# Dependency-free filler matmuls on the tensor engine: in the front section wherever the projection plan leaves a fill point empty, and at the start of the back section

A Trainium2 kernel in raw Bass, reviewed for correctness before it was run.

## The reference

~~~python
import jax, jax.numpy as jnp
from jax import lax
import numpy as np
D_MODEL = 1024
BATCH = 1
SEQ = 512
DEPTH = 1
N_META = 16
SB_BLOCK = 128
PAD = SB_BLOCK - N_META
SB_HEADS = 8
SB_HEAD_DIM = 64
SB_WIDTH = SB_HEADS * SB_HEAD_DIM
DN_HEADS = 8
DN_HEAD_DIM = 64
DN_WIDTH = DN_HEADS * DN_HEAD_DIM
DN_CONV = 4
DN_CHUNK = 64
PEER_HEADS = 8
PEER_N_KEYS = 128
PEER_N_EXPERTS = PEER_N_KEYS * PEER_N_KEYS
PEER_QUERY_DIM = 256
PEER_HALF = PEER_QUERY_DIM // 2
PEER_TOPK = 16
PEER_TOKEN_BLOCK = 256
EPS = 1e-6
IN_SPLITS = [SB_WIDTH, SB_WIDTH, SB_WIDTH, 3 * DN_WIDTH, DN_WIDTH, DN_HEADS, DN_HEADS, D_MODEL, D_MODEL]
IN_COLS = sum(IN_SPLITS)
kernel_name = "hybrid_stickbreak_gdn_peer_block"
def rms_norm(x, g):
    xf = x.astype(jnp.float32)
    y = xf * lax.rsqrt(jnp.mean(xf * xf, axis=-1, keepdims=True) + EPS)
    return (y * g.astype(jnp.float32)).astype(x.dtype)
def l2_norm(x):
    xf = x.astype(jnp.float32)
    return (xf * lax.rsqrt(jnp.sum(xf * xf, axis=-1, keepdims=True) + EPS)).astype(x.dtype)
def causal_depthwise_conv(x, w):
    K, C = w.shape
    return lax.conv_general_dilated(
        x, w[:, None, :].astype(x.dtype), window_strides=(1,), padding=[(K - 1, 0)],
        dimension_numbers=("NWC", "WIO", "NWC"), feature_group_count=C)
def stick_breaking_attention(q, k, v, key_valid):
    B, H, Lp, d = q.shape
    nb = Lp // SB_BLOCK
    scale = d ** -0.5
    qb = q.reshape(B, H, nb, SB_BLOCK, d).transpose(2, 0, 1, 3, 4)
    kpos = jnp.arange(Lp)
    def one_block(args):
        q_blk, i = args
        t = i * SB_BLOCK + jnp.arange(SB_BLOCK)
        z = jnp.einsum("bhqd,bhkd->bhqk", q_blk, k).astype(jnp.float32) * scale
        visible = (kpos[None, :] < t[:, None]) & key_valid[None, :]
        log_beta = jax.nn.log_sigmoid(z)
        log_one_minus = jnp.where(visible, jax.nn.log_sigmoid(-z), 0.0)
        log_remaining = lax.cumsum(log_one_minus, axis=3, reverse=True) - log_one_minus
        a = jnp.where(visible, jnp.exp(log_beta + log_remaining), 0.0)
        return jnp.einsum("bhqk,bhkd->bhqd", a.astype(v.dtype), v)
    out = lax.map(one_block, (qb, jnp.arange(nb)))
    return out.transpose(1, 2, 0, 3, 4).reshape(B, H, Lp, d)
def gated_delta_rule_chunked(q, k, v, beta, g):
    out_dtype = v.dtype
    f32 = jnp.float32
    B, H, Lp, dk = q.shape
    dv = v.shape[-1]
    C = DN_CHUNK
    n = Lp // C
    def chunk(a):
        return a.astype(f32).reshape(B, H, n, C, *a.shape[3:])
    q = chunk(q) * (dk ** -0.5)
    k, v, beta = chunk(k), chunk(v), chunk(beta)
    g = jnp.cumsum(chunk(g), axis=-1)
    idx = jnp.arange(C)
    lower_incl = idx[:, None] >= idx[None, :]
    strict_lower = idx[:, None] > idx[None, :]
    decay = jnp.exp(jnp.where(lower_incl, g[..., :, None] - g[..., None, :], -jnp.inf))
    k_beta = k * beta[..., None]
    v_beta = v * beta[..., None]
    m = jnp.where(strict_lower, jnp.einsum("bhncd,bhnsd->bhncs", k_beta, k) * decay, 0.0)
    eye = jnp.eye(C, dtype=f32)
    t_inv = lax.linalg.triangular_solve(eye + m, jnp.broadcast_to(eye, m.shape),
                                        left_side=True, lower=True, unit_diagonal=True)
    u = jnp.einsum("bhncs,bhnsd->bhncd", t_inv, v_beta)
    w = jnp.einsum("bhncs,bhnsd->bhncd", t_inv, k_beta * jnp.exp(g)[..., None])
    attn_intra = jnp.einsum("bhncd,bhnsd->bhncs", q, k) * decay
    q_decay = q * jnp.exp(g)[..., None]
    k_tail = k * jnp.exp(g[..., -1:] - g)[..., None]
    g_last = jnp.exp(g[..., -1])
    def step(S, inp):
        u_i, w_i, a_i, qd_i, kt_i, gl_i = inp
        v_new = u_i - jnp.einsum("bhcd,bhde->bhce", w_i, S)
        o = jnp.einsum("bhcd,bhde->bhce", qd_i, S) + jnp.einsum("bhcs,bhse->bhce", a_i, v_new)
        S = S * gl_i[..., None, None] + jnp.einsum("bhcd,bhce->bhde", kt_i, v_new)
        return S, o
    xs = (jnp.moveaxis(u, 2, 0), jnp.moveaxis(w, 2, 0), jnp.moveaxis(attn_intra, 2, 0),
          jnp.moveaxis(q_decay, 2, 0), jnp.moveaxis(k_tail, 2, 0), jnp.moveaxis(g_last, 2, 0))
    S0 = jnp.zeros((B, H, dk, dv), f32)
    _, o = lax.scan(step, S0, xs)
    return jnp.moveaxis(o, 0, 2).reshape(B, H, Lp, dv).astype(out_dtype)
def peer_ffn(h, w_q, sub_keys, u_tab, v_tab):
    B, L, D = h.shape
    T = B * L
    hf = h.reshape(T, D)
    q = (hf @ w_q).reshape(T, PEER_HEADS, 2, PEER_HALF)
    s = jnp.einsum("thpc,pkc->thpk", q, sub_keys.astype(q.dtype)).astype(jnp.float32)
    s1, i1 = lax.top_k(s[:, :, 0], PEER_TOPK)
    s2, i2 = lax.top_k(s[:, :, 1], PEER_TOPK)
    cand_s = (s1[..., :, None] + s2[..., None, :]).reshape(T, PEER_HEADS, PEER_TOPK * PEER_TOPK)
    cand_i = (i1[..., :, None] * PEER_N_KEYS + i2[..., None, :]).reshape(T, PEER_HEADS, PEER_TOPK * PEER_TOPK)
    top_s, pos = lax.top_k(cand_s, PEER_TOPK)
    expert_idx = jnp.take_along_axis(cand_i, pos, axis=-1)
    gate = jax.nn.softmax(top_s, axis=-1)
    HK = PEER_HEADS * PEER_TOPK
    nblk = -(-T // PEER_TOKEN_BLOCK)
    pad = nblk * PEER_TOKEN_BLOCK - T
    hp = jnp.pad(hf, ((0, pad), (0, 0))).reshape(nblk, PEER_TOKEN_BLOCK, D)
    ip = jnp.pad(expert_idx.reshape(T, HK), ((0, pad), (0, 0))).reshape(nblk, PEER_TOKEN_BLOCK, HK)
    gp = jnp.pad(gate.reshape(T, HK).astype(h.dtype), ((0, pad), (0, 0))).reshape(nblk, PEER_TOKEN_BLOCK, HK)
    def one_block(args):
        xb, ib, gb = args
        u = u_tab[ib]
        act = jax.nn.gelu(jnp.einsum("td,ted->te", xb, u), approximate=False)
        return jnp.einsum("te,ted->td", act * gb, v_tab[ib])
    y = lax.map(one_block, (hp, ip, gp)).reshape(nblk * PEER_TOKEN_BLOCK, D)[:T]
    return y.reshape(B, L, D)
def hybrid_layer(h, norm1_g, w_in, sb_q_norm_g, sb_k_norm_g, dn_conv_w, dn_a_log, dn_dt_bias,
                 dn_out_norm_g, w_sb_out, w_dn_out, w_o, norm2_g, peer_w_q, peer_sub_keys, peer_u, peer_v):
    B, L, D = h.shape
    f32 = jnp.float32
    xn = rms_norm(h, norm1_g)
    proj = xn @ w_in
    cuts = [int(c) for c in np.cumsum(IN_SPLITS)[:-1]]
    sb_q, sb_k, sb_v, dn_qkv, dn_z, dn_b, dn_a, gate_sb, gate_dn = jnp.split(proj, cuts, axis=-1)
    def heads(t, n_heads):
        return t.reshape(B, L, n_heads, -1).transpose(0, 2, 1, 3)
    def pad4(t):
        return jnp.pad(t, ((0, 0), (0, 0), (PAD, 0), (0, 0)))
    def pad3(t):
        return jnp.pad(t, ((0, 0), (0, 0), (PAD, 0)))
    q = rms_norm(heads(sb_q, SB_HEADS), sb_q_norm_g)
    k = rms_norm(heads(sb_k, SB_HEADS), sb_k_norm_g)
    v = heads(sb_v, SB_HEADS)
    key_valid = jnp.arange(L + PAD) >= PAD
    o_sb = stick_breaking_attention(pad4(q), pad4(k), pad4(v), key_valid)[:, :, PAD:]
    o_sb = o_sb.transpose(0, 2, 1, 3).reshape(B, L, SB_WIDTH)
    qkv = jax.nn.silu(causal_depthwise_conv(dn_qkv, dn_conv_w))
    dq, dk, dv = jnp.split(qkv, 3, axis=-1)
    dq = l2_norm(heads(dq, DN_HEADS))
    dk = l2_norm(heads(dk, DN_HEADS))
    dv = heads(dv, DN_HEADS)
    beta = jax.nn.sigmoid(dn_b.astype(f32)).transpose(0, 2, 1)
    g = (-jnp.exp(dn_a_log.astype(f32)) *
         jax.nn.softplus(dn_a.astype(f32) + dn_dt_bias.astype(f32))).transpose(0, 2, 1)
    o_dn = gated_delta_rule_chunked(pad4(dq), pad4(dk), pad4(dv), pad3(beta), pad3(g))[:, :, PAD:]
    o_dn = rms_norm(o_dn.transpose(0, 2, 1, 3), dn_out_norm_g) * jax.nn.silu(
        dn_z.reshape(B, L, DN_HEADS, DN_HEAD_DIM))
    o_dn = o_dn.reshape(B, L, DN_WIDTH)
    mix = jax.nn.sigmoid(gate_sb) * (o_sb @ w_sb_out) + jax.nn.sigmoid(gate_dn) * (o_dn @ w_dn_out)
    h = h + mix @ w_o
    h = h + peer_ffn(rms_norm(h, norm2_g), peer_w_q, peer_sub_keys, peer_u, peer_v)
    return h
def setup_inputs(seed: int = 0) -> dict:
    key = jax.random.key(seed)
    ks = jax.random.split(key, 20)
    f32 = jnp.float32
    def nrm(k, shape, s):
        return jax.random.normal(k, shape, f32) * s
    dt = jnp.exp(jax.random.uniform(ks[8], (DEPTH, DN_HEADS), f32, np.log(1e-3), np.log(1e-1)))
    return {
        "x": nrm(ks[0], (BATCH, SEQ, D_MODEL), 1.0),
        "meta_tokens": nrm(ks[1], (N_META, D_MODEL), 1.0),
        "norm1_g": 1.0 + nrm(ks[2], (DEPTH, D_MODEL), 0.02),
        "w_in": nrm(ks[3], (DEPTH, D_MODEL, IN_COLS), D_MODEL ** -0.5),
        "sb_q_norm_g": 1.0 + nrm(ks[4], (DEPTH, SB_HEAD_DIM), 0.02),
        "sb_k_norm_g": 1.0 + nrm(ks[5], (DEPTH, SB_HEAD_DIM), 0.02),
        "dn_conv_w": nrm(ks[6], (DEPTH, DN_CONV, 3 * DN_WIDTH), DN_CONV ** -0.5),
        "dn_a_log": jnp.log(jax.random.uniform(ks[7], (DEPTH, DN_HEADS), f32, 1.0, 16.0)),
        "dn_dt_bias": dt + jnp.log(-jnp.expm1(-dt)),
        "dn_out_norm_g": 1.0 + nrm(ks[9], (DEPTH, DN_HEAD_DIM), 0.02),
        "w_sb_out": nrm(ks[10], (DEPTH, SB_WIDTH, D_MODEL), SB_WIDTH ** -0.5),
        "w_dn_out": nrm(ks[11], (DEPTH, DN_WIDTH, D_MODEL), DN_WIDTH ** -0.5),
        "w_o": nrm(ks[12], (DEPTH, D_MODEL, D_MODEL), D_MODEL ** -0.5),
        "norm2_g": 1.0 + nrm(ks[13], (DEPTH, D_MODEL), 0.02),
        "peer_w_q": nrm(ks[14], (DEPTH, D_MODEL, PEER_HEADS * PEER_QUERY_DIM), D_MODEL ** -0.5),
        "peer_sub_keys": nrm(ks[15], (DEPTH, 2, PEER_N_KEYS, PEER_HALF), PEER_HALF ** -0.5),
        "peer_u": nrm(ks[16], (DEPTH, PEER_N_EXPERTS, D_MODEL), D_MODEL ** -0.5),
        "peer_v": nrm(ks[17], (DEPTH, PEER_N_EXPERTS, D_MODEL), 0.5),
    }
def reference(x, meta_tokens, norm1_g, w_in, sb_q_norm_g, sb_k_norm_g, dn_conv_w, dn_a_log, dn_dt_bias,
              dn_out_norm_g, w_sb_out, w_dn_out, w_o, norm2_g, peer_w_q, peer_sub_keys, peer_u, peer_v):
    B = x.shape[0]
    meta = jnp.broadcast_to(meta_tokens.astype(x.dtype)[None], (B, N_META, x.shape[-1]))
    h = jnp.concatenate([meta, x], axis=1)
    for l in range(DEPTH):
        h = hybrid_layer(h, norm1_g[l], w_in[l], sb_q_norm_g[l], sb_k_norm_g[l], dn_conv_w[l],
                         dn_a_log[l], dn_dt_bias[l], dn_out_norm_g[l], w_sb_out[l], w_dn_out[l], w_o[l],
                         norm2_g[l], peer_w_q[l], peer_sub_keys[l], peer_u[l], peer_v[l])
    return h[:, N_META:]
_drawn_inputs = setup_inputs
def setup_inputs(seed=0):
    import zlib
    import numpy as np
    out = dict(_drawn_inputs(seed))
    spreads = {}
    factors = {'sb_q_norm_g': 4.344, 'sb_k_norm_g': 4.16, 'dn_out_norm_g': 2.833}
    for name, (base, spread) in spreads.items():
        noise = np.random.default_rng([zlib.crc32(name.encode()), seed]).standard_normal(out[name].shape)
        drawn = base * np.exp(spread * noise) if base else spread * noise
        out[name] = __import__('jax').numpy.asarray(drawn.astype(out[name].dtype))
    for name, factor in factors.items():
        out[name] = (out[name] * factor).astype(out[name].dtype)
    return out
~~~

## The kernel before

This version passed the check below.

Parts that the change does not touch are left out, as marked.

~~~python
import itertools
import math
from contextlib import ExitStack
import concourse.bass as bass
from concourse import mybir
ALU = mybir.AluOpType
ACT = mybir.ActivationFunctionType
F32 = mybir.dt.float32
F32R = mybir.dt.float32r
F16 = mybir.dt.float16
U32 = mybir.dt.uint32
AX_X = mybir.AxisListType.X
P = 128
D = 1024
DC = D // P
META = 16
SEQ = 512
TOK = META + SEQ
NT = SEQ // P
HEADS = 8
HD = 64
PAIRS = HEADS // 2
EPS = 1e-6
KEYS = 128
TOPK = 16
HK = HEADS * TOPK
LEVELS = 7
def tile_rows(n):
    return META if n == 0 else P
def tile_cols(n):
    return (0, META) if n == 0 else (META + (n - 1) * P, META + n * P)
def both(ap, count):
    p, w = ap.shape
    return ap.rearrange("p (a w) -> p a w", a=1).broadcast_to([p, count, w])
class Turn:
    def __init__(self, eng, sem):
        self.eng, self.sem, self.base, self.count = eng, sem, 0, 0
    def __call__(self, instruction):
        self.count += 1
        instruction.then_inc(self.sem, 1)
    def wait(self):
        self.eng.wait_ge(self.sem, self.base + self.count)
    def then(self, instruction):
        self(instruction)
        self.wait()
def products(nc, out, stationary, moving, first, last):
    (sh, sl), (mh, ml) = stationary, moving
    nc.tensor.matmul(out, sh, mh, start=first, stop=False)
    nc.tensor.matmul(out, sh, ml, start=False, stop=False)
    return nc.tensor.matmul(out, sl, mh, start=False, stop=last)
def constants(nc, ctx, c):
    sb = c["sb"]
    for name in ("ones", "ident", "tri", "blocks", "strict"):
        c[name] = sb(ctx, name, [P, P])
    for name in ("negones", "neglow"):
        with ExitStack() as raw:
            c[name] = sb(raw, name, [P, P])
        c[name + "_r"] = sb(ctx, name + "_r", [P, P], F32R)
    c["ident_r"], c["hide"] = sb(ctx, "ident_r", [P, P], F32R), sb(ctx, "hide", [P, P], F32R)
    c["iota"] = sb(ctx, "iota", [P, 2 * P], F16)
    c["iotaf"] = sb(ctx, "iotaf", [P, TOPK])
    c["eps"] = sb(ctx, "eps", [P, 1])
    c["gains"] = sb(ctx, "gains", [P, DC])
    c["small"] = sb(ctx, "small", [P, 28])
FRONT_RING = 3
MID = TOK // 2
GATES = 2 * DC
PROJ_ROWS = {"k": 0, "dq": 1, "dk": 2, "dv": 3}
PAIR_CHUNKS = ("dq", "dk", "dv", "z", "k", "q")
FIRST = len(PAIR_CHUNKS)
GATES_PER_PAIR = (3, 3, 3, 7)
def chunk_list():
    chunks = [(kind, 0) for kind in PAIR_CHUNKS]
    gate = 0
    for i in range(PAIRS):
        chunks += [("gate", gate + g) for g in range(GATES_PER_PAIR[i])]
        gate += GATES_PER_PAIR[i]
        if i + 1 < PAIRS:
            chunks += [(kind, i + 1) for kind in PAIR_CHUNKS]
    assert gate == GATES
    return chunks
CHUNKS = chunk_list()
def chunk_banks(j):
    if CHUNKS[j][0] in PROJ_ROWS:
        if j >= FIRST and CHUNKS[j][0] == "dq":
            return (0, 1)
        return (4, 5) if j < FIRST and j % 2 else (6, 7)
    return (6 + j % 2,)
def last_in_banks(j):
    return max([b for b in range(j) if set(chunk_banks(b)) & set(chunk_banks(j))], default=None)
ATT = [(e, kb) for e in range(2) for kb in range(NT, -1, -1)]
DIAG = [x for x in ATT if x[1] > 0]
LEVEL_TILES = [(l, n) for l in range(LEVELS) for n in range(NT + 1) if n > 0 or l < 4]
STEP_TILES = [x for x in LEVEL_TILES if x[0] > 0]
MASKED_TILES = [x for x in STEP_TILES if x[0] < LEVELS - 1]
UNITS = [("z", 0), ("z", 1), ("soft", 0)]
for _a in range(len(ATT)):
    UNITS += [("products" if _a % 2 else "level", _a // 2 + 1), ("cum", _a)]
    UNITS += [("z", _a + 2)] if _a + 2 < len(ATT) else []
    UNITS += [("soft", _a + 1)] if _a + 1 < len(ATT) else []
UNITS += [("level", 6), ("pv", 0), ("pv", 1), ("products", 6)]
A_OFF = {4: 0, 3: 128, 2: 384, 1: 768, 0: 1280}
A_COLS = 1792
def first_query(kb):
    return max(kb - 1, 0) * P
class Plan:
    def __init__(self):
        room = [("start", 8), ("sums", 4), ("grow1", 3), ("sums2", 4), ("grow2", 3), ("grow3", 3), ("grow4", 3),
                ("turned", 6)]
        room += [(("kk", n), 2) for n in range(NT + 1)] + [("inverse0", 4)]
        for u, (unit, a) in enumerate(UNITS):
            room += [(("level", a), 2)] if unit == "level" else []
            room += [(("unit", u), 1 if unit == "cum" and UNITS[u + 1][0] == "z" else 0)]
        room += [("wt", 4)]
        room += [(("chain", n, s), 4) for n in range(NT + 1) for s in range(2)] + [("onorm", 2), ("end", 4)]
        self.steps, self.round, self.split, self.take = {}, {}, {}, {}
        quota = [FIRST + sum(GATES_PER_PAIR[:i + 1]) + FIRST * min(i + 1, PAIRS - 1) for i in range(PAIRS)]
        order = [(i, name, count) for i in range(PAIRS) for name, count in room]
        j, k, ended = FIRST, 0, {b: -2 for b in range(FIRST)}
        for at, (i, name, count) in enumerate(order):
            if name == "end":
                count = 8 * len(CHUNKS)
            while count and j < quota[i]:
                before = last_in_banks(j)
                if k == 0 and before is not None and ended[before] + 2 > at and not (
                        name == "end" and ended[before] + 1 == at):
                    break
                n = min(count, DC - k)
                self.steps.setdefault((i, name), []).append((j, k, k + n))
                if k < DC // 2 <= k + n:
                    half_at = at
                    if j + 2 < len(CHUNKS):
                        self.round.setdefault((i, name), []).append(j + 2)
                k, count = k + n, count - n
                if k == DC:
                    ended[j] = at
                    if j + 2 < len(CHUNKS):
                        later = at + 1 if half_at == at and name != "end" else at
                        self.split.setdefault(order[later][:2], []).append(j + 2)
                    if name == "end":
                        self.take.setdefault((i, name), []).append(j)
                    else:
# ... lines 143 to 146 left out
META_BANK = {1: 5, 3: 4}
CONVOLVED_AT = {"wt": (0, 6), 0: (6, 7), 1: (7, 9), 2: (9, 11), 3: (11, 12)}
PLAN = Plan()
def front(nc, c, ap, gates_dram, mixed_dram, rows_dram):
    with ExitStack() as own:
        sb = lambda name, shape, dt=F32: c["sb"](own, name, shape, dt)
        sem = lambda name: own.enter_context(nc.semaphore(name))
# ... lines 154 to 212 left out
        yp, ys0 = sb("y", [P, NT + 1, 2, 2, HD // 2]), sb("y_meta", [P, 2, META])
        wt = egr
        dead = decays[:, :, :, :, :].rearrange("p n e w t -> p (n e w t)")
        az = dead[:, 0:2 * SEQ].rearrange("p (s t) -> p s t", t=SEQ)
        vns = dead[:, 2 * SEQ:2 * SEQ + (NT + 1) * P].rearrange("p (n t) -> p n t", t=P)
        bank = own.enter_context(nc.psum_tensor("psB", [P, 8, 512], F32))
# ... lines 219 to 228 left out
        S = {name: sem(name) for name in names}
# ... lines 230 to 238 left out
        small = c["small"]
        gq, gk, gdn = small[:, 16:17], small[:, 17:18], small[:, 18:19]
        a_log, dt_bias = small[:, 0:8], small[:, 8:16]
        g, beta, G, neg_beta_exp, tail, last_g = (scalars[:, k, :, :] for k in range(6))
        PER = dict(convolved=3, blocks_ready=5, silued=3, squares=4, norm_sums=4, logs=4, roots=4,
                   qk_ready=1, transposed=1, kv_ready=1, decay_arg=5, decay_beta=5,
                   row_exp=1, decay_exp=5, decay_masked=5, kk=5, kk_used=5, first_level=5, qd_ready=1,
                   level_ready=len(MASKED_TILES), xt_ready=5, x_transposed=5, x_ready=5, y_ready=len(STEP_TILES),
                   y_copied=len(STEP_TILES), x_products=len(STEP_TILES), x_updated=len(STEP_TILES), wt_ready=1,
                   wt_copied=1, v_new_ready=5, v_new_copied=5, o_ready=1, state_product=4, state_ready=4, o_copied=1,
                   o_squared=1, o_sum=1, o_log=1, o_root=1, z_ready=1, z_scores=10, z_ln=10, z_soft=10,
                   soft_split=10, later_summed=8, later_high=8, later_ready=8, cumulated=10, att_exp=10, att_out=1, att_stored=1,
                   o_normed=1, o_final=1, state_blank=1, att_inputs=1, state_decayed=1)
        inc = lambda ins, name, by=1: ins.then_inc(S[name], by)
        def waiter(eng, i):
            def wait(name, k):
                eng.wait_ge(S[name], i * PER[name] + k)
            return wait
        def kk_bank(n):
            return 4 if n % 2 else 2
        def y_bank(t):
            return 2 if t % 2 else 4
        def v_bank(n):
            return 5 if n % 2 else 2
        def half_cols(ap, a, odd):
            lead = " ".join("pqr"[:len(ap.shape) - 1])
            ap = ap.rearrange(f"{lead} (k two b) -> {lead} k two b", two=2, b=1 << a)
            return ap[:, :, odd, :] if len(lead) == 1 else ap[:, :, :, odd, :]
        halves = [slice(0, HD), slice(HD, P)]
        flat = lambda ap: ap.rearrange("p a b -> p (a b)")
        def slot(n, w, r):
            return x0[0:r, n, 0, :, 0:r] if w == 0 else xt[0:r, n, :, 0:r]
        def last_level(l, n):
            return l == LEVELS - 1 or (n == 0 and l == 3)
        def pair_scalar(kind, i, rows, n):
            return scalars[0:rows, kind, n, 2 * i:2 * i + 2]
        def split_at(places, part, i, name):
            for j in places.get((i, name), ()):
                part(j)
        @block.sync
        def _(sp):
            def load(j):
                kind, i = CHUNKS[j]
                if j >= FRONT_RING:
                    sp.wait_ge(S["w_used"], j - FRONT_RING + 1)
                source = {"k": ("w_full", i), "dq": ("w_full", PAIRS + i), "dk": ("w_full", 2 * PAIRS + i),
                          "dv": ("w_full", 3 * PAIRS + i), "q": ("w_xonly", i), "z": ("w_xonly", PAIRS + i),
                          "gate": ("w_xonly", 2 * PAIRS + i)}[kind]
                sp.dma_start(ring[:, j % FRONT_RING, :, :], ap[source[0]][source[1]]).then_inc(
                    w_loaded[j % FRONT_RING], 16)
            def store_gate(j):
                g_no = CHUNKS[j][1]
                sp.wait_ge(S["w_taken"], j + 1)
                sp.dma_start(gates_dram[g_no], gate_out[:, g_no % 2, :]).then_inc(gate_stored[g_no % 2], 16)
            def store_mixed(i):
                sp.wait_ge(S["att_stored"], i + 1)
                sp.dma_start(mixed_dram[i], att_sb[:, :]).then_inc(mixed_stored[0], 16)
                sp.wait_ge(S["o_final"], i + 1)
                sp.dma_start(mixed_dram[i + PAIRS], os_[:, :]).then_inc(mixed_stored[1], 16)
            for k in range(DC):
                sp.dma_start(x[:, k, :], ap["xT"][k]).then_inc(x_loaded[k], 16)
                if k == 0:
                    sp.dma_start(c["gains"][:, :], ap["gain1"]).then_inc(smalls, 16)
                sp.dma_start(wv[:, k, :], ap["w_vba"][k]).then_inc(v_loaded[k], 16)
                if k == 0:
                    sp.dma_start(c["small"][:, :], ap["small"]).then_inc(smalls, 16)
                    sp.dma_start(c["conv_w"][:, :, :, :], ap["conv_w"]).then_inc(smalls, 16)
            stored = 0
            for j in range(len(CHUNKS)):
                load(j)
                if j >= 4 and CHUNKS[j - 4][0] == "gate":
                    store_gate(j - 4)
                if stored < PAIRS - 1 and j >= FIRST and PLAN.pair_of_end[j - FRONT_RING] > stored:
                    store_mixed(stored)
                    stored += 1
            for j in range(len(CHUNKS) - 4, len(CHUNKS)):
                store_gate(j)
            store_mixed(PAIRS - 1)
            for s in range(2):
                sp.wait_ge(gate_stored[s], 16 * GATES // 2)
                sp.wait_ge(mixed_stored[s], 16 * PAIRS)
        @block.gpsimd
        def _(pool):
# ... lines 322 to 329 left out
            def select(ap_, compare, fill, base, pattern, channel):
                return pool.affine_select(out=ap_, in_=ap_, compare_op=compare, fill=fill, base=base, pattern=pattern,
                                          channel_multiplier=channel)
            turn(select(c["ident"][:, :], ALU.not_equal, 1.0, 0, [[-1, P]], 1))
# ... lines 334 to 356 left out
            def load_rows(i):
# ... lines 358 to 361 left out
                source = rows_dram[:, 2 * i:2 * i + 2, :].rearrange("k (a e) t -> a k e t", a=1)
                pool.dma_start(rows_all[:, :, :, :], source.broadcast_to([P, 2, 2, TOK])).then_inc(rows_loaded, 16)
            pool.wait_ge(S["rows_copied"], 1)
            for n in range(NT + 1):
# ... lines 366 to 370 left out
            for i in range(PAIRS):
                wait = waiter(pool, i)
                for n in range(NT + 1):
# ... lines 374 to 376 left out
                    inc(nc.gpsimd.affine_select(out=part, in_=part, compare_op=ALU.is_ge, fill=0.0, base=0,
                                                pattern=[[0, 2], [1, r]], channel_multiplier=-1), "decay_masked")
                def level(l):
                    for n in range(NT + 1):
                        if (l, n) not in LEVEL_TILES:
# ... lines 382 to 600 left out
        def _(dve):
# ... lines 602 to 715 left out
            for i in range(PAIRS):
# ... lines 717 to 819 left out
                for u, (unit, a) in enumerate(UNITS):
# ... lines 821 to 843 left out
                    elif unit == "soft":
# ... lines 845 to 847 left out
                        if a >= 2:
                            wait("cumulated", a - 1)
                            wait("later_ready", len([x for x in ATT[:a - 1] if x[1] > 0]))
                        for part in (sp_, soft_h):
                            last = nc.vector.scalar_tensor_tensor(out=part[0:r, a % 2, q0:], in0=bank[0:r, a % 2, q0:],
# ... lines 853 to 862 left out
                    at("unit", u)
                wait("x_updated", len(STEP_TILES))
                for e in range(2):
                    last = nc.vector.memset(bank[e * HD:(e + 1) * HD, 3, (1 - e) * HD:(2 - e) * HD], 0.0)
                inc(last, "state_blank")
                at("wt")
                wait("later_ready", len(DIAG))
                convolve_next(i, "wt")
                for n in range(NT + 1):
# ... lines 872 to 881 left out
                    convolve_next(i, n)
                    at("chain", n, 1)
                wait("o_ready", 1)
                if i:
                    dve.wait_ge(mixed_stored[1], 16 * i)
                inc(nc.vector.tensor_copy(os_[:, :], bank[:, 1, :]), "o_copied")
                at("onorm")
                wait("o_root", 1)
                inc(nc.vector.scalar_tensor_tensor(out=os_[:, :], in0=os_[:, :], scalar=gdn, in1=rt[:, 0, 0:SEQ],
# ... lines 891 to 893 left out
                inc(nc.vector.tensor_tensor(os_[:, :], os_[:, :], zs[:, :], ALU.mult), "o_final")
                at("end")
                wait("o_final", 1)
                inc(nc.vector.nop(), "pair_done")
        @block.tensor
        def _(pe):
            mm = nc.tensor.matmul
            def step(j, k):
                r, banks = j % FRONT_RING, chunk_banks(j)
                if k == 0:
# ... lines 904 to 906 left out
                    before = last_in_banks(j)
                    if before is not None:
                        pe.wait_ge(S["w_taken"], before + 1)
                w = (ring_h[:, r, k, :], ring_l[:, r, k, :])
                if len(banks) == 2:
                    for s, b in enumerate(banks):
                        t = slice(s * MID, (s + 1) * MID)
                        last = products(nc, bank[:, b, 0:MID], w, (xh[:, k, t], xl[:, k, t]), k == 0, k == DC - 1)
                else:
                    last = products(nc, bank[:, banks[0], :], w, (xh[:, k, META:], xl[:, k, META:]), k == 0, k == DC - 1)
                if k == DC - 1:
                    inc(last, "w_used")
            def v_step(t, n, k):
                lo_col = 0 if n == 0 else tile_cols(n)[0]
                tokens = tuple(part[:, k, lo_col:lo_col + P] for part in (xh, xl))
                for s in range(2):
                    cols = slice(s * MID, (s + 1) * MID)
# ... lines 924 to 935 left out
                        mm(bank[:, 6, 32 + n:33 + n], sq_sum[:, lo_col:lo_col + P], c["ones"][:, 0:1], start=True,
                           stop=True)
                    mm(bank[:, 6, 0:META], c["ones"][:, :], sq_sum[:, 0:META], start=True, stop=True)
                    inc(mm(bank[:, 7, :], c["ones"][:, :], sq_sum[:, META:], start=True, stop=True), "sums_done")
                for t, n in enumerate((1, 2, 3)):
                    v_step(t, n, k)
            for t, n in ((3, 4), (4, 0)):
                pe.wait_ge(S["v_first"], t - 2)
                pe.wait_ge(S["v_second"], t - 2)
                for k in range(DC):
                    v_step(t, n, k)
            pe.wait_ge(S["norm_roots"], 2)
            for k in range(DC):
                step(0, k)
            pe.wait_ge(S["v_first"], 3)
            pe.wait_ge(S["v_second"], 3)
            for k in range(DC):
                step(1, k)
            pe.wait_ge(S["v_first"], NT)
            pe.wait_ge(S["g_ready"], 1)
            mm(bank[:, 0, 0:40], c["tri"][:, :], g, start=True, stop=True)
            mm(bank[:, 1, 0:8], c["ones"][0:META, :], scalars[0:META, 0, 0, :], start=True, stop=True)
            inc(mm(bank[:, 1, 8:40], c["ones"][:, :], scalars[:, 0, 1:, :], start=True, stop=True), "G_done")
            for j in range(2, FIRST):
                for k in range(DC):
                    step(j, k)
                if j == 3:
                    pe.wait_ge(S["exps_done"], 1)
                    for at, kind in enumerate((2, 1)):
                        last = nc.tensor.transpose(bank[0:40, 0, at * P:(at + 1) * P], scalars[:, kind, :, :].rearrange(
                            "p n h -> p (n h)"), c["ident"][:, :])
                    inc(last, "rows_turned")
            for i in range(PAIRS):
                wait = waiter(pe, i)
                half = lambda e: slice(e * HD, (e + 1) * HD)
                def fill(*name):
                    for j, k0, k1 in PLAN.steps.get((i, name[0] if len(name) == 1 else name), ()):
                        for k in range(k0, k1):
                            step(j, k)
                def square_sums(s):
                    wait("squares", s + 1)
                    last = mm(bank[:, s, :], c["blocks"][:, :], sq[:, s, META:], start=True, stop=True)
                    if s % 2:
                        last = mm(bank[:, META_BANK[s], 0:META], c["blocks"][:, :], sq[:, s, 0:META], start=True, stop=True)
                    inc(last, "norm_sums")
                fill("start")
                for s in range(4):
                    square_sums(s)
                fill("sums")
                fill("grow1")
                fill("sums2")
                for n in range(2, NT + 1):
                    fill(f"grow{n}")
                wait("qk_ready", 1)
                wait("logs", 4)
                wait("silued", 3)
                for n in range(1, NT + 1):
                    lo, hi = tile_cols(n)
                    nc.tensor.transpose(bank[:, 4, (n - 1) * P:n * P], kq[:, n, 0, :], c["ident"][:, :])
                    nc.tensor.transpose(bank[:, 2, (n - 1) * P:n * P], act_[:, 2, lo:hi], c["ident"][:, :])
                nc.tensor.transpose(bank[0:META, 5, 0:P], kq[:, 0, 0, 0:META], c["ident"][:, :])
                inc(nc.tensor.transpose(bank[0:META, 5, P:2 * P], act_[:, 2, 0:META], c["ident"][:, :]), "transposed")
                fill("turned")
                wait("kv_ready", 1)
                for n in range(NT + 1):
                    r, w = tile_rows(n), 2 if n else 1
                    if n >= 2:
                        wait("kk_used", n - 1)
                    for e in range(2):
                        last = mm(bank[0:r, kk_bank(n) + e, 0:w * r].rearrange("p (w c) -> p w c", w=w),
                                  kq[half(e), n, 0, 0:r], kq[half(e), n, 0:w, 0:r], start=True, stop=True)
                    inc(last, "kk")
                    fill("kk", n)
                for n in range(NT + 1):
                    r = tile_rows(n)
                    if n >= 2:
                        wait("x_ready", n - 1)
                    wait("xt_ready", n + 1)
                    for e in range(2):
                        last = nc.tensor.transpose(bank[0:r, y_bank(n), e * r:(e + 1) * r], xt[0:r, n, e, 0:r],
                                                   c["ident"][0:r, 0:r])
                    inc(last, "x_transposed")
                fill("inverse0")
                for u, (unit, a) in enumerate(UNITS):
                    tiles = [n for n in range(NT + 1) if (a, n) in STEP_TILES]
                    if unit == "level":
                        for n in tiles:
                            t, r = STEP_TILES.index((a, n)), tile_rows(n)
# ... lines 1024 to 1037 left out
                            elif a < LEVELS - 1:
                                for b in range(2):
                                    nc.tensor.transpose(bank[:, y_bank(t), (1 + b) * P:(2 + b) * P], flat(x0[:, n, b, :, :]),
                                                        c["ident"][:, :])
                                last = mm(y.rearrange("p (k h) -> p k h", h=1 << a), flat(ml[:, a % 2, n, :, :]),
# ... lines 1043 to 1053 left out
                            if n == tiles[1]:
                                fill("level", a)
                    elif unit == "products":
                        for n in tiles:
                            t, r = STEP_TILES.index((a, n)), tile_rows(n)
# ... lines 1059 to 1062 left out
                            for e in range(2 if n == 0 else 0):
                                blocks = lambda w: made[0:r, (2 * w + e) * r // 2:(2 * w + e + 1) * r // 2].rearrange(
                                    "p (k b) -> p k b", b=1 << a)
                                if not last_level(a, n):
                                    mm(blocks(0), xt[0:r, n, e, 0:r], half_cols(ys0[0:r, e, :], a, 0), start=True, stop=True)
                                last = mm(blocks(1), ys0[0:r, e, :], half_cols(xt[0:r, n, e, 0:r], a, 1), start=True,
# ... lines 1069 to 1111 left out
                    elif unit == "pv":
                        if a == 0:
                            wait("att_exp", len(ATT))
                        for kb in range(2) if a == 0 else range(2, NT + 1):
                            r, q0 = tile_rows(kb), first_query(kb)
# ... lines 1117 to 1121 left out
                    fill("unit", u)
                wait("x_updated", len(STEP_TILES))
                for n in range(1, NT + 1):
                    for e in range(2):
# ... lines 1126 to 1172 left out
FEW = P
TILE_DOTS = 25
ROUTE_DOTS = (NT - 1) * TILE_DOTS
FIRST_DOTS = P
MANY = SEQ - FEW
GATE_TOKENS = 8
ROUTED_AT = (13, 33, 53, 73)
CORNERS = ((0, 1, 16), (1, 2, 8), (3, 4, 4), (7, 8, 2), (15, 1, 1))
CANDS = sum(a * b for _, a, b in CORNERS)
PAIRS_A = ROUTED_AT[-1] + 1
PAIRS_B = MANY // GATE_TOKENS
BLOCK = 64
PER_BLOCK = BLOCK // GATE_TOKENS
BLOCKS = -(-MANY // BLOCK)
KEPT = 2
STORED = (BLOCKS - KEPT) * BLOCK
GATE_CHUNKS = 4
QUAD, QUADS = 4, 4
ROW_PARTS = 4
STORES = [len(range(b, BLOCKS - KEPT, 2)) for b in range(2)]
HALF_ROWS = KEYS * BLOCK
ROW_BANK = 0
TURN_BANK = 2
ROUTE_BANKS = (3, 4, 5)
GELU_AT = 1
MIX, OUT, QUERY, U, V = 0, DC, 2 * DC, 4 * DC, 4 * DC + KEYS
def back(nc, c, ap, mix_gates, mixed, acts_dram, gates_dram, out):
    R = 4
    N = KEYS
    u_rows, v_dram = ap["peer_u_rows"], ap["peer_v"]
    with ExitStack() as own:
        sb = lambda name, shape, dt=F32: c["sb"](own, name, shape, dt)
        sem = lambda name: own.enter_context(nc.semaphore(name))
# ... lines 1206 to 1268 left out
        ps = own.enter_context(nc.psum_tensor("psE", [P, 8, 512], F32))
# ... lines 1270 to 1296 left out
        S = {n: sem("e_" + n) for n in names}
# ... lines 1298 to 1372 left out
        def _(act):
# ... lines 1374 to 1391 left out
            def normed_row(k):
                act.wait_ge(S["x_normed"], k + 1)
                nc.scalar.activation(xh[:, k, :], normed[:, k % 2, FEW:], ACT.Copy).then_inc(S["x_hi"], 1)
            def store_scores(q):
                act.wait_ge(S["scored"], q + 1)
                nc.scalar.activation(scores[:, :, q, :], ps[:, 4 + q % 2, :].rearrange("p (t k) -> p t k", k=KEYS),
                                     ACT.Copy).then_inc(S["score_stored"], 1)
            def gelu(j):
                act.wait_ge(S["chunk_used"], U + j + 1)
                if j >= R:
                    act.wait_ge(acts_stored[j % R], 16 * (j // R))
                nc.scalar.activation(acts[:, j % R, :], ps[:, 6 + j % 2, 0:MANY], ACT.Gelu).then_inc(S["gelu_done"], 1)
            def exponents(i):
                act.wait_ge(S["shifted"], i + 1)
# ... lines 1406 to 1513 left out
        def _(dve):
# ... lines 1515 to 1536 left out
            def residual(m):
                dve.wait_ge(S["chunk_used"], OUT + m + 1)
                dve.wait_ge(x_loaded[m % 2], 16 * (m // 2 + 1))
                v.tensor_tensor(h[:, m, :], x[:, m % 2, :], ps[:, 4 + m % 2, :], ALU.add).then_inc(S["h_ready"], 1)
                if 2 <= m:
                    sum_squares(m - 1)
# ... lines 1543 to 1561 left out
            def take_query(q):
                dve.wait_ge(S["chunk_used"], QUERY + q + 1)
                if q >= 2:
                    dve.wait_ge(S["scored"], q - 1)
                v.tensor_tensor(query[:, q % 2, :], ps[:, 2 + q % 2, :], rstd[:, :], ALU.mult).then_inc(S["query_ready"], 1)
            few = itertools.count()
            gaps = itertools.count()
# ... lines 1569 to 1574 left out
            def step(last):
                nonlocal count
                count += 1
                last.then_inc(S["route_steps"], 1)
                dve.wait_ge(S["route_steps"], count)
            def best(values, found, index, lo8, middle, end):
                for x, o in zip(values, found):
                    last = v.max(o[:, lo8:lo8 + 8], x)
# ... lines 1583 to 1756 left out
            dve.wait_ge(S["lo_done"], U + PAIRS_A + 3)
            for p in range(PAIRS_B):
                one_hot(p)
                if p >= 2:
                    few_next()
                low(U + PAIRS_A + 3 + p)
            trailing = FIRST_DOTS - ROUTE_DOTS - (PAIRS_B - 2)
            rest = N - PAIRS_A - 3 - PAIRS_B
            for k in range(rest):
                for _ in range(k * trailing // rest, (k + 1) * trailing // rest):
                    few_next()
                low(U + N - rest + k)
            low(V)
            low(V + 1)
            weigh(0)
            weigh(1)
            low(V + 2)
            low_w(0)
            for j in range(N):
                if j + 2 < N:
                    weigh(j + 2)
                if j + 1 < N:
                    low_w(j + 1)
                if j + 3 < N:
                    low(V + j + 3)
                if j == GELU_AT + 2:
                    few_weigh()
                for _ in range(few_upto(j - 1) if j else FIRST_DOTS, few_upto(j)):
                    few_next()
            for m in range(DC):
                dve.wait_ge(S["y_done"], m + 1)
                v.tensor_tensor(h[:, m, :], h[:, m, :], ps[:, m, :], ALU.add).then_inc(S["y_added"], 1)
        @block.tensor
        def _(pe):
            def split_weights(s):
                return lambda k: tuple(part[:, s % R, k * P:(k + 1) * P] for part in (wh, wl))
            def mix(m):
                w = split_weights(MIX + m)
                pe.wait_ge(S["lo_done"], MIX + m + 1)
                if m >= 2:
                    pe.wait_ge(S["gate_used"], m - 1)
                for k in range(DC):
                    if m == 0:
                        pe.wait_ge(S["mixed_lo"], k + 1)
                    last = products(nc, ps[:, 2 * (m % 2) + k // 4, :], w(k), (oh[:, k, :], ol[:, k, :]), k % 4 == 0,
                                    k % 4 == 3)
                last.then_inc(S["chunk_used"], 1)
            def project_out(m):
                w = split_weights(OUT + m)
                pe.wait_ge(S["lo_done"], OUT + m + 1)
                if m >= 2:
                    pe.wait_ge(S["h_ready"], m - 1)
                for k in range(DC):
                    if m == 0:
                        pe.wait_ge(S["mix_lo"], k + 1)
                    last = products(nc, ps[:, 4 + m % 2, :], w(k), (mh_[:, k, :], ml_[:, k, :]), k == 0, k == DC - 1)
                last.then_inc(S["chunk_used"], 1)
            def project_query(q):
                w = split_weights(QUERY + q)
                pe.wait_ge(S["lo_done"], QUERY + q + 1)
                if q == 0:
                    pe.wait_ge(S["h_summed"], DC - 2)
                    nc.tensor.matmul(ps[:, 0, :], c["ones"][:, :], sq_sum[:, :], start=True, stop=False)
                if q >= 2:
                    pe.wait_ge(S["query_ready"], q - 1)
                for k in range(DC):
                    if q == 0:
                        pe.wait_ge(S["hg_lo"], k + 1)
                    last = products(nc, ps[:, 2 + q % 2, :], w(k), (oh[:, k, :], ol[:, k, :]), k == 0, k == DC - 1)
                    if q == 0 and k == 3:
                        pe.wait_ge(S["h_squared"], DC)
                        nc.tensor.matmul(ps[:, 0, :], c["ones"][:, :], sq[:, (DC - 1) % 2, :], start=False,
                                         stop=True).then_inc(S["squares_done"], 1)
                last.then_inc(S["chunk_used"], 1)
            def score(q):
# ... lines 1832 to 1834 left out
                for t in range(NT):
                    last = nc.tensor.matmul(ps[:, 4 + q % 2, t * P:(t + 1) * P], query[:, q % 2, t * P:(t + 1) * P],
                                            keys[:, q % 2, :], start=True, stop=True)
                last.then_inc(S["scored"], 1)
            def turn_rows(k):
                pe.wait_ge(S["x_normed"], k + 1)
                nc.tensor.matmul(ps[:, ROW_BANK + k // 4, (k % 4) * P:(k % 4 + 1) * P], normed[:, k % 2, 0:FEW],
                                 c["ident"][:, :], start=True, stop=True).then_inc(S["rows_turned"], 1)
            def activations(j):
# ... lines 1844 to 1848 left out
                for k in range(DC):
                    cols = slice(k * P, (k + 1) * P)
                    last = products(nc, ps[:, 6 + j % 2, 0:MANY], (wh[:, j % R, cols], wl[:, j % R, cols]),
                                    (xh[:, k, :], xl[:, k, :]), k == 0, k == DC - 1)
                last.then_inc(S["chunk_used"], 1)
            def turn(i):
# ... lines 1855 to 1857 left out
                for k in range(3):
                    last = nc.tensor.transpose(ps[:, TURN_BANK, k * P:(k + 1) * P], picked[:, k, :], c["ident"][:, :])
                last.then_inc(S["turned"], 1)
            def gates(p):
                pe.wait_ge(S["hot_ready"], 2 * p + 2)
                pe.wait_ge(S["values_ready"], p + 1)
                for g in range(2):
                    if p >= 1:
                        pe.wait_ge(S["gates_moved"], 2 * p - 1 + g)
                    for q in range(4):
                        t = g * 4 + q
                        o = ps[:, 4 + g, q * KEYS:(q + 1) * KEYS]
                        of = lambda hot: hot[:, p % 2, t // 2, :, t % 2]
                        nc.tensor.matmul(o, of(first), of(high), start=True, stop=False)
                        last = nc.tensor.matmul(o, of(first), of(low16), start=False, stop=True)
                    last.then_inc(S["gates_made"], 1)
            def outputs(j):
# ... lines 1875 to 1913 left out
def build(nc, ap, out):
    gates = nc.dram_tensor("mix_gates", (2 * DC, P, SEQ), F32).ap()
    head_rows = nc.dram_tensor("head_rows", (2, HEADS, TOK), F32).ap()
    mixed = nc.dram_tensor("mixed_heads", (DC, P, SEQ), F32).ap()
    gate_rows = nc.dram_tensor("expert_gates", (KEYS, BLOCKS - KEPT, KEYS, BLOCK), F32).ap()
    acts = nc.dram_tensor("expert_acts", (KEYS // QUAD, KEYS, QUAD, MANY), F32).ap()
    with ExitStack() as ctx:
        c = {"sb": lambda own, name, shape, dt=F32: own.enter_context(nc.sbuf_tensor(name, shape, dt))}
        c["dma_sem"] = lambda name: ctx.enter_context(nc.semaphore(name))
# ... lines 1923 to 1965 left out
def kernel(**inputs):
# ... lines 1967 to 1971 left out
    ap = {name[3:]: nc.dram_tensor(name, a.shape, F32, kind="ExternalInput").ap() for name, a in arrays.items()}
    out = nc.dram_tensor("out", (DC, P, SEQ), F32, kind="ExternalOutput").ap()
# ... lines 1974 to 1978 left out
~~~

## The change

The tensor engine's clock drops when it sits idle, so the change gives it throwaway products to run while it would otherwise wait. In the front section, `fill` issues a number of them chosen by `idle_at` wherever `PLAN.steps` has no projection work. These fall mostly in the last pair, whose projections run out early, and at `onorm` in every pair. The back section opens with ten identity products that cover its first weight loads. All of them write PSUM bank 7, which also serves projection chunks in the front and expert activations later in the back, and nothing reads their results.

~~~diff
--- before.py
+++ after.py
@@ -47,8 +47,11 @@
     (sh, sl), (mh, ml) = stationary, moving
     nc.tensor.matmul(out, sh, mh, start=first, stop=False)
     nc.tensor.matmul(out, sh, ml, start=False, stop=False)
     return nc.tensor.matmul(out, sl, mh, start=False, stop=last)
+def idle_products(nc, out, stationary, moving, count):
+    for _ in range(count):
+        nc.tensor.matmul(out, stationary, moving, start=True, stop=True)
 def constants(nc, ctx, c):
     sb = c["sb"]
     for name in ("ones", "ident", "tri", "blocks", "strict"):
         c[name] = sb(ctx, name, [P, P])
@@ -271,8 +274,20 @@
         def last_level(l, n):
             return l == LEVELS - 1 or (n == 0 and l == 3)
         def pair_scalar(kind, i, rows, n):
             return scalars[0:rows, kind, n, 2 * i:2 * i + 2]
+        def idle_at(i, name):
+            if name == "onorm":
+                return 5
+            if i + 1 < PAIRS:
+                return 0
+            if name in ("wt", "end"):
+                return 4 if name == "wt" else 12
+            if name[0] == "level":
+                return 3
+            if name[0] == "unit":
+                return 2 if UNITS[name[1]][0] == "cum" else 0
+            return 2 - (name[2] == 0) if name[0] == "chain" else 0
         def split_at(places, part, i, name):
             for j in places.get((i, name), ()):
                 part(j)
         @block.sync
@@ -968,11 +983,14 @@
             for i in range(PAIRS):
                 wait = waiter(pe, i)
                 half = lambda e: slice(e * HD, (e + 1) * HD)
                 def fill(*name):
-                    for j, k0, k1 in PLAN.steps.get((i, name[0] if len(name) == 1 else name), ()):
+                    name = name[0] if len(name) == 1 else name
+                    for j, k0, k1 in PLAN.steps.get((i, name), ()):
                         for k in range(k0, k1):
                             step(j, k)
+                    if (i, name) not in PLAN.steps:
+                        idle_products(nc, bank[:, 7, :], xh[:, 0, 0:P], xh[:, 0, META:], idle_at(i, name))
                 def square_sums(s):
                     wait("squares", s + 1)
                     last = mm(bank[:, s, :], c["blocks"][:, :], sq[:, s, META:], start=True, stop=True)
                     if s % 2:
@@ -1789,8 +1807,10 @@
         @block.tensor
         def _(pe):
             def split_weights(s):
                 return lambda k: tuple(part[:, s % R, k * P:(k + 1) * P] for part in (wh, wl))
+            idle_products(nc, ps[:, 7, :].rearrange("p (a t) -> p a t", t=P), c["ident_r"][:, :],
+                          c["ident_r"][:, :].rearrange("p (a t) -> p a t", a=1).broadcast_to([P, 4, P]), 10)
             def mix(m):
                 w = split_weights(MIX + m)
                 pe.wait_ge(S["lo_done"], MIX + m + 1)
                 if m >= 2:
~~~

## The check

The check is the build for the chip, then a run in the instruction-level simulator with its race detector on. The run must end, and the outputs must be finite and agree with the reference within bounds. The ways it can end:

A. it passes
B. a data race: two accesses to the same memory (SBUF, PSUM or DRAM) that nothing orders, a PSUM bank conflict among them
C. a semaphore race: a wait that different increments can meet, or an increment or clear that is not ordered with a wait and can change what the wait sees
D. deadlock or hang: instructions wait on each other for ever, whether the build finds the cycle, the simulator stops, or the run times out
E. NaN or inf turns up in an output or on the way
F. wrong values: finite, but they differ from the reference by more than the check allows
G. a read of memory that was never written or still holds another tile's data, or an access out of bounds
H. the build refuses the kernel: no space, an operand or instruction that the hardware rules do not allow, or a check of the builder such as low-precision accumulation
I. the chip stops the program with an error

## The review, before the run

**Operands and shapes.**
- Front: stationary `xh[:, 0, 0:P]` is 128 wide and moving `xh[:, 0, META:]` is 512 wide, into the 512 columns of `bank[:, 7, :]`. `step` and `v_step` already use `xh` both ways, so dtype and initialisation hold.
- Back: `ident_r` against itself broadcast to `[P, 4, P]`, into a `[P, 4, P]` view of one bank. It is allocated in the outer context. Its fill is not shown, but its use as a front constant is likely.
- `idle_at` handles both string and tuple names. No semaphore is added or incremented, so no count shifts and no new wait can hang.

**Filler inside an open accumulation.** A filler with `start=True` in the middle of a bank-7 chunk would destroy the sum. `cum` 8 and `cum` 9 have room 0, so they always lack steps, and the plan has to be traced.
- Pair 3 owns chunks 33..39, in banks 7,6,7,6,7,6,7, which is 56 steps.
- The entries through `inverse0` hold 34+10+4 = 48 steps, and no bank rule breaks them. Chunks 33..38 end there.
- Chunk 39 takes level 1 (2), cum 0 (1), cum 1 (1), level 2 (2), cum 2 (1) and cum 3 (1). All these entries have steps, so no filler lands inside it. Safe.

**`onorm` in pairs 0 to 2.** Each pair needs 72 steps and finishes at `("chain", 0, 0)`, so `onorm` is empty and five fillers run.
- Pairs 0 and 2: the last bank-7 chunks are 13 and 31. Chunks 14 and 32 begin in bank 6 behind `pe.wait_ge(S["w_taken"], before + 1)` with `before` 13 and 31, so those reads are ordered.
- Pair 1: chunk 23 is `q` in bank 7, so its take is not covered by that wait. It should fall at `("chain", 0, 1)`. If VectorE does it, as the take of `query` in the back suggests, the later `state_ready` signals that TensorE waits for at chain tiles 2..4 order it before `onorm`. Probably safe.

**Chunk 39 in pair 3: the place that deserves the least trust.**
- Its last step is issued in the fill of `cum` 3, unit 16. The taker then reads all 512 columns of bank 7 into `gate_out`, and by the plan's pattern the take belongs to the next entry, `("unit", 17)`, which is z 5.
- The next filler is `("level", 3)`, in unit 19 after `tiles[1]`: three products into bank 7.
- Between the two, TensorE does z 5, nothing visible for soft 4, then level-3 tiles 0 and 1. The bank rotation suggests z 5 waits for `att_exp` of block 3, which only answers `cum` 3. The level tiles need `x_updated` from products 2 (unit 15), older `y_copied`, and Pool's `level_ready`. All of these seem to be signalled before the taker reaches unit 17.
- The first VectorE signal that TensorE waits for and that is certainly after that take is `soft_split` for block 4. TensorE needs it only at `cum` 4, unit 20, one unit too late.
- A detour through `later_ready` is absent: block 4 is `kb = 0`, which is not in `DIAG`.
- Real chunks guard this reuse with the `w_taken` wait in `step`. `idle_products` has no such wait, and no chunk 40 exists to bring TensorE to `w_taken >= 40`.

That leaves a VectorE read and a TensorE write of the same bank and quadrants with no visible edge. The Trainium skill's PSUM page says the hardware does not arbitrate such a pair and that software must order it by semaphore. In likely timing the take finishes first, so values would probably survive. A detector that judges by ordering would still object.

**Front to back.** The 12 fillers at `end` signal nothing, and their `xh` storage is released when the front context closes. Safety rests on the block exit draining TensorE, which is not visible. Back bank 7 is first used by `activations`, also on TensorE, so that reuse is ordered.

**Numerics.** Filler results are never read, and later chunks restart the bank with `start`. Finite operands give finite products.

Chances: A 0.30, B 0.61, C 0.01, D 0.01, E 0.01, F 0.02, G 0.02, H 0.02, I 0.00.

Forecast: B

## The result

The version failed with a data race.

~~~text
PsumBankConflict: PSUM bank conflict (core 0): PE WRITE(psB) and the earlier DVE READ(psB) both use PSUM bank 7, partitions 0-31, and nothing orders them: the earlier instruction is DVE instruction #678 and engine PE is only synchronized with DVE instructions through #673. Two engines may not access one 2048-byte PSUM bank within the same 32-partition quadrant at the same time, reads included and whether or not their bytes overlap (here partitions 0-127 on DVE and 0-127 on PE): the bank is one single-ported RAM per partition and the hardware does not arbitrate. On trn2 the NEFF runs to completion and NRT reports TRAINIUM_NC_ERROR_TYPE_PSUM_COLLISION (NRT_EXEC_COMPLETED_WITH_ERR, code 1004), a colliding read can return corrupted data and a colliding Activation or DVE write is mostly dropped; measured for every pairing of a PE write, an Activation read or write and a DVE read or write in one block, clean across quadrants and across banks. Order the two with a semaphore wait, or put them on different banks. (neuron-cc's scheduler fences such pairs, in a pass concourse does not run; Tile serializes the accesses to each PSUM bank.)
Prior Instruction I-3384 : DVE TensorTensor wait:S[gate_stored1]>=112 out=[dt.float32@gate_out_set+512:[[1024, 128], [1, 512]]] in=[dt.float32@psB_set+3584:[[4096, 128], [1, 512]], dt.float32@rstd_set+16:[[528, 128], [1, 512]]] op=AluOpType.mult  update:S[w_taken]++1
Current Instruction I-6805 :  PE Matmult out=[dt.float32@psB_set+3584:[[4096, 128], [1, 512]]] in=[dt.float32r@xh_set+16:[[4224, 128], [1, 512]], dt.float32r@xh_set:[[4224, 128], [1, 128]]] start_tensor_calc=True stop_tensor_calc=True tile_size=(128, 128) tile_position=(0, 0) 
~~~

## The repair

A later version passed the same check. Against the failing version:

~~~diff
--- before.py
+++ after.py
@@ -982,19 +982,20 @@
                     inc(last, "rows_turned")
             for i in range(PAIRS):
                 wait = waiter(pe, i)
                 half = lambda e: slice(e * HD, (e + 1) * HD)
                 def fill(*name):
                     name = name[0] if len(name) == 1 else name
                     for j, k0, k1 in PLAN.steps.get((i, name), ()):
                         for k in range(k0, k1):
                             step(j, k)
-                    if (i, name) not in PLAN.steps:
+                    if (i, name) not in PLAN.steps and idle_at(i, name):
+                        pe.wait_ge(S["w_taken"], CHUNKS.index(("q", i + 1)) + 1 if i + 1 < PAIRS else len(CHUNKS))
                         idle_products(nc, bank[:, 7, :], xh[:, 0, 0:P], xh[:, 0, META:], idle_at(i, name))
                 def square_sums(s):
                     wait("squares", s + 1)
                     last = mm(bank[:, s, :], c["blocks"][:, :], sq[:, s, META:], start=True, stop=True)
                     if s % 2:
                         last = mm(bank[:, META_BANK[s], 0:META], c["blocks"][:, :], sq[:, s, 0:META], start=True, stop=True)
                     inc(last, "norm_sums")
                 fill("start")
                 for s in range(4):
~~~

## Why

**The lines.** The change sends throwaway products into bank 7 with nothing before them to wait on:

`idle_products(nc, bank[:, 7, :], xh[:, 0, 0:P], xh[:, 0, META:], idle_at(i, name))`

Bank 7 also holds projection chunks, and by the message VectorE reads out at least the last of them. A real chunk reuses a bank only after `pe.wait_ge(S["w_taken"], before + 1)` in `step`. The filler path has no such wait.

**Which read.** The VectorE instruction reads `psB_set+3584`, which is 7 × 512, so bank 7. It writes `gate_out_set+512`, the odd gate slot, and updates `w_taken`. It waits for `gate_stored1` at 112, which is seven stores at 16 each. The odd gates before gate 15 number seven (1, 3, ..., 13), so this fits the take of gate 15. Counting `chunk_list`, that is chunk 39, the last chunk.

**Which write.** The matmul has start and stop both set, stationary `xh_set` at 0 and moving `xh_set+16`, which is `META`. Those are the operands of the front filler.

**Order on TensorE in pair 3.** Chunks 33 to 39 are 56 steps.
- The plan entries through `inverse0` hold 48, so chunk 39 is left over.
- It takes 2 + 1 + 1 + 2 + 1 + 1 steps at level 1, cum 0, cum 1, level 2, cum 2 and cum 3. It therefore ends at `("unit", 16)`.
- The next fill point with a nonzero `idle_at` is `("level", 3)`, with three products.
- No chunk 40 exists, so no later `step` brings TensorE to `w_taken` of 40.

The tool states the gap directly: the take is VectorE instruction 678, and TensorE is synchronized only through 673. In this run the read came first, but no semaphore made it so.

**The repair.** The added line is the cure:

`pe.wait_ge(S["w_taken"], CHUNKS.index(("q", i + 1)) + 1 if i + 1 < PAIRS else len(CHUNKS))`

In pair 3 it waits for 40, and the take of chunk 39 itself carries the increment. That is a real ordering of read before write, not a way around the detector. Later fillers follow on the same engine.

The added condition `and idle_at(i, name)` does not order the banks. It keeps the new wait off empty fill points that issue no fillers. In pair 0, for instance, `("unit", 0)` has room 0 and no steps. There TensorE would wait for `w_taken` of 15, while the products of chunk 14 stand later in its own code. By the code that would hang (not run).

For pairs 0 to 2 the wait asks for 15, 24 and 33 at `onorm`. The report names only the last gate's take, so nothing shown says those waits were needed. For pairs 0 and 2 an existing `w_taken` wait before chunk 14 or 32 already covers the last bank-7 chunk.

The back section's ten identity products are unchanged by the repair and passed, so they had no part in the fault.

**Not settled.** The message does not name the fill point; `("level", 3)` is the earliest that the plan allows. The lines that place the take on VectorE are left out, as are most of the waits that would map numbers 673 and 678 to units.

## On a chip

It could do harm: the PSUM page of the Trainium skill says that the chip does not arbitrate such a pair, raises `PSUM_COLLISION` and mostly returns wrong data to the colliding reader. If a filler landed before the take, its `start=True` product would overwrite the last gate chunk, which by the code then goes into `gates_dram`. Whether the two really meet in time on a chip was not run.

## The review in hindsight

The review was right in letter, bank, chunk and missing wait. The deciding step was tracing the plan to its last chunk and seeing that the usual guard had no successor to carry it: "`idle_products` has no such wait, and no chunk 40 exists to bring TensorE to `w_taken >= 40`."

It then looked for an indirect edge. It found that the next VectorE signal TensorE needs comes at `cum` 4, "one unit too late", and that the detour through `later_ready` is absent because block 4 is not in `DIAG`. The tool's gap between 673 and 678 agrees with that, though the visible lines do not let the numbers be matched to units.

It placed the take on VectorE at `("unit", 17)` from the plan's pattern and marked this as inference. The message confirms the engine but not the unit. It also treated `onorm` in pairs 0 to 2 and the back's fillers as probably safe; the report named neither, and the repaired version passed with the back's fillers unchanged.

## What to carry to other kernels

A filler instruction whose result nobody reads still writes its PSUM bank, so it needs the same ordering after the bank's last reader as a real producer. When the guard for reusing a bank sits in the path of the next real item, check what follows the last item, where no next one brings the wait. When adding such a wait, restrict it to the places that issue the instruction, and check that any of the waiting engine's own work that the awaited signal depends on comes earlier in its code.
